# One transformer layer: forgetting attention, HGRN recurrence and paged cache

A Trainium2 kernel in raw Bass, and a series of changes to it. Each change is traced through the code, then its result is given.

The kernel runs a whole layer in phases; `phase_end` drains each compute engine and makes it wait until the other three have reached the same count. The weights of the numbered units arrive on SP's DMAs in two `w_raw` slots, ACT rounds them to a high part, DVE subtracts to get the low part, and `project` on PE adds three products of high and low parts into one of two PSUM accumulators. Units of work are numbered by `number`, and semaphores such as `w_lo_ready` and `unit_done` count units, and `acc_read` counts accumulator reads, so that a slot is reused only after its last reader. Attention and the HGRN recurrence run per group and per head in loops, with PE transposing and multiplying, ACT and DVE emptying PSUM, and Pool moving states, masks and cache pages. All cross-engine order comes from explicit semaphore waits.

## The inputs

The reference program's inputs, by name, type and shape:

~~~text
x_prompt: float32 [1, 1024, 1024]
x_sample: float32 [8, 8, 1024]
c_prompt: float32 [1, 1024]
c_sample: float32 [8, 1024]
cache_k: float32 [1, 80, 128, 8, 64]
cache_v: float32 [1, 80, 128, 8, 64]
cache_logf: float32 [1, 80, 128, 8]
state_hgrn: float32 [1, 8, 4, 128, 128]
page_table: int32 [8, 8]
ada_w: float32 [1, 1024, 6144]
ada_b: float32 [1, 6144]
norm_mix_pre: float32 [1, 1024]
norm_mix_post: float32 [1, 1024]
norm_mlp_pre: float32 [1, 1024]
norm_mlp_post: float32 [1, 1024]
w_in: float32 [1, 1024, 5640]
hgrn_lower_bounds: float32 [2, 512]
hgrn_onorm: float32 [1, 128]
fox_b_f: float32 [1, 8]
w_br_h: float32 [1, 512, 1024]
w_br_f: float32 [1, 512, 1024]
w_out: float32 [1, 1024, 1024]
w_mlp_up: float32 [1, 1024, 4096]
w_mlp_down: float32 [1, 4096, 1024]
~~~

## The kernel

This version passes the check below. Parts that the changes do not touch are left out, as marked.

~~~python
from contextlib import ExitStack
import concourse.bass as bass
from concourse import mybir
F32 = mybir.dt.float32
F32R = mybir.dt.float32r
BF16 = mybir.dt.bfloat16
I32 = mybir.dt.int32
ALU = mybir.AluOpType
ACT = mybir.ActivationFunctionType
AX = mybir.AxisListType.X
P = 128
NEG = -1e30
EPS = 1e-6
HG_CHUNK = 32
def build_layer(nc, x_prompt, x_sample, c_prompt, c_sample, cache_k, cache_v, cache_logf, state_hgrn, page_table,
                ada_w, ada_b, norm_mix_pre, norm_mix_post, norm_mlp_pre, norm_mlp_post, w_in, hgrn_lower_bounds,
                hgrn_onorm, fox_b_f, w_br_h, w_br_f, w_out, w_mlp_up, w_mlp_down,
                y_prompt, y_sample, k_prompt, v_prompt, logf_prompt, s_prompt, k_sample, v_sample, logf_sample,
                s_sample):
    _, L, D = x_prompt.shape
    NB, LS, _ = x_sample.shape
    TS = NB * LS
    T = L + TS
    KD = D // P
    NT = L // P
    _, NPHYS, PAGE, FH, DH = cache_k.shape
    NPG = page_table.shape[1]
    PAST = NPG * PAGE
    HH, DK, DV = state_hgrn.shape[2:]
    HW, FW = HH * DK, FH * DH
    FF = w_mlp_up.shape[2]
    NM = ada_w.shape[2] // P
    NC = 1 + NB
    G = FW // P
    CP = P // HG_CHUNK
    NCH = L // HG_CHUNK
    MB = 512
    NMB = FF // MB
    UT = MB // P
    assert (L, D, TS, PAGE, DK, DV, DH, KD, G, HH) == (1024, 1024, 64, P, P, P, 64, 8, 4, 4)
    O_HQ, O_HF, O_HI, O_HG = 0, HW, 2 * HW, 3 * HW
    O_FQ, O_FK, O_FV = 4 * HW, 4 * HW + FW, 4 * HW + 2 * FW
    O_FF = O_FV + FW
    O_MG = O_FF + FH
# ... lines 45 to 47 left out
    NV = V_L1 + HH
    U_FF, U_FOX, U_HG = 0, 1, 1 + 3 * G
    U_MG = U_HG + 4 * HH
    U_OUT = U_MG + 2 * KD
    U_MLP = U_OUT + KD
# ... lines 53 to 68 left out
    x1_dram = nc.dram_tensor("x1_scratch", [P, KD, T], F32, kind="Internal").ap()
    with ExitStack() as ctx:
        def sb(name, shape, dt=F32):
            return ctx.enter_context(nc.sbuf_tensor(name, shape, dt))
        def sem(name):
            return ctx.enter_context(nc.semaphore(name))
# ... lines 75 to 108 left out
        with nc.sbuf_tensor("mix", [P, G + HH, T], F32) as mix:
            pass
        u_hi, u_lo = sb("u_hi", [P, UT, T], F32R), sb("u_lo", [P, UT, T], F32R)
        WORK = 15360
        work = sb("work", [P, WORK])
        def cut(at, *shape, rows=P):
            n = 1
            for s in shape:
                n *= s
            assert at + n <= WORK
            v = work[0:rows, at:at + n]
            if len(shape) == 2:
                v = v.rearrange("p (a b) -> p a b", b=shape[1])
            if len(shape) == 3:
                v = v.rearrange("p (a b c) -> p a b c", b=shape[1], c=shape[2])
            return v
        psum = ctx.enter_context(nc.psum_tensor("psum", [P, 8 * 512], F32))
        def bank(i, a=0, b=512, rows=P):
            return psum[0:rows, 512 * i + a:512 * i + b]
        def acc(slot):
            return psum[:, 1536 * slot:1536 * slot + T]
        PIECES = [(0, 512), (512, 1024), (1024, T)]
# ... lines 131 to 138 left out
        ada_used, vecs_tr, vecs_copied, c_ready, mod_ready, mod_done = map(
            sem, ("ada_used", "vecs_tr", "vecs_copied", "c_ready", "mod_ready", "mod_done"))
        x_sumsq, x_ms, x_rstd, x_scaled, h_tr, h_raw, h_split = map(
            sem, ("x_sumsq", "x_ms", "x_rstd", "x_scaled", "h_tr", "h_raw", "h_split"))
        lf_tr, lf_exp, lf_abs, lf_ln, lf_min, lf_ready, lf_out_tr, lf_out_copied, lf_new_moved, d_ready = map(
            sem, ("lf_tr", "lf_exp", "lf_abs", "lf_ln", "lf_min", "lf_ready", "lf_out_tr", "lf_out_copied",
# ... lines 145 to 174 left out
        order = ("pe", "act", "dve", "pool")
        passed = {e: sem(f"waits_passed_{e}") for e in order + ("sp",)}
        def past_waits(eng, me):
            eng.sem_inc(passed[me], 1)
        def phase_end(eng, me, k):
            eng.drain().then_inc(done_of[me], 1)
            for o in order:
                if o != me:
                    eng.wait_ge(done_of[o], k)
        def split_hi(act, n, slot, landed):
            act.wait_ge(raw_landed[slot], landed)
            if not (isinstance(n, int) and n < 2):
                act.wait_ge(unit_done, n - 1)
            nc.scalar.activation(w_hi[:, slot, :], w_raw[:, slot, :], ACT.Copy).then_inc(w_hi_ready, 1)
        def split_lo(dve, n, slot):
            dve.wait_ge(w_hi_ready, n + 1)
            nc.vector.tensor_sub(w_lo[:, slot, :], w_raw[:, slot, :], w_hi[:, slot, :].bitcast(F32))\
                .then_inc(w_lo_ready, 1)
        def number(base, per, it, j):
            return base + j + per * it, (base + j) % 2, 16 * ((base + j) // 2 + 1) + 16 * (per // 2) * it
        def project(pe, n, slot, acc_no=None, acc_slot=None, acc_free=False):
            acc_no, acc_slot = (n, slot) if acc_no is None else (acc_no, acc_slot)
            hi, lo = h_hi, h_lo
            pe.wait_ge(w_lo_ready, n + 1)
            pe.wait_ge(w_hi_ready, n + 1)
            if not (acc_free or (isinstance(n, int) and n < 2)):
                pe.wait_ge(acc_read, acc_no - 1)
            out = acc(acc_slot)
            for k in range(KD):
                wh, wl = (w[:, slot, P * k:P * k + P] for w in (w_hi, w_lo))
                for w, m in ((wh, hi), (wh, lo), (wl, hi)):
                    for a, b in PIECES:
                        last = nc.tensor.matmul(out[:, a:b], w, m[:, k, a:b], start=(k == 0 and w is wh and m is hi),
                                                stop=(k == KD - 1 and w is wl))
            last.then_inc(unit_done, 1)
        ada_ring = [cut(4096 * i, 4096) for i in range(3)]
        xs_tile = cut(12288, 1024, rows=TS)
        h_tmp = [cut(13312, 512), cut(13824, 512)]
        junk = cut(14336, 1024)
        mix_tail = mix[:, :, :].rearrange("p a b -> p (a b)")[:, NT * 1024:]
# ... lines 215 to 226 left out
        probsT = [cut(fat + 4096, NT, P), cut(fat + 5120, NT, P)]
        f_otok = cut(fat + 6144, NT, P)
        scan_ones = cut(640 + 3 * T + L + L // 2, L, rows=TS)
        sK, sKT, sV = cut(0, NPG, FW), cut(4096, G, PAST), cut(8192, NPG, FW)
# ... lines 231 to 244 left out
        states = [cut(ring + P * i, P) for i in range(8)]
        a_mask = [cut(ring + 1024, P), cut(ring + 1152, P)]
        a_mask_s = cut(ring + 1280, TS, rows=TS)
        s_states = cut(ring + 1344, NB, DV)
# ... lines 249 to 267 left out
        def by_batch(ap):
            return ap.rearrange("p (b l) -> p b l", l=LS)
        def per_batch(v, d):
            return v[:, d, 1:NC].unsqueeze(2).broadcast_to([P, NB, LS])
        block = ctx.enter_context(nc.Block())
        @block.sync
        def _(sp):
            def rows(at, n, src):
                sp.dma_start(vec_rows[at:at + n, :], src).then_inc(vecs_landed, 16)
            rows(V_AB, NM, ada_b[0].rearrange("(k p) -> k p", p=P))
            rows(V_N1, KD, norm_mix_pre[0].rearrange("(k p) -> k p", p=P))
# ... lines 279 to 282 left out
            rows(V_L0, 2 * HH, hgrn_lower_bounds[0:2].rearrange("r (h p) -> (r h) p", p=P))
            sp.dma_start(c_rows[0:KD, :], c_prompt[0].rearrange("(k p) -> k p", p=P)).then_inc(vecs_landed, 16)
            sp.dma_start(c_rows[KD:NC * KD, :], c_sample.rearrange("b (k p) -> (b k) p", p=P))\
                .then_inc(vecs_landed, 16)
            sp.dma_start(fox_b[:, :], fox_b_f.rearrange("a h -> h a")).then_inc(vecs_landed, 16)
            for i in range(3):
                sp.dma_start(ada_ring[i].rearrange("p (k n) -> p k n", n=512), ada_v[:, :, 512 * i:512 * i + 512])\
                    .then_inc(ada_landed[i], 16)
            with sp.Fori(0, NM // 12 - 1) as it:
                for i in range(3):
                    sp.wait_ge(ada_used, 3 * it + i + 1)
                    sp.dma_start(ada_ring[i].rearrange("p (k n) -> p k n", n=512),
                                 ada_v[:, :, bass.ds((3 * it + (3 + i)) * 512, 512)]).then_inc(ada_landed[i], 16)
            def load(n, slot, src, width=P):
                if not (isinstance(n, int) and n < 2):
                    sp.wait_ge(w_lo_ready, n - 1)
                    if not isinstance(n, int):
                        past_waits(sp, "sp")
                sp.dma_start(w_raw[:, slot, :].rearrange("p (k n) -> p k n", n=width), src)\
                    .then_inc(raw_landed[slot], 16)
            load(U_FF, 0, w_in_v[:, :, O_FF:O_FF + P])
            for g in range(G):
                for j, off in enumerate((O_FK, O_FV, O_FQ)):
                    n, slot, _ = number(U_FOX, 0, 0, 3 * g + j)
                    load(n, slot, w_in_v[:, :, off + P * g:off + P * g + P])
            with sp.Fori(0, HH) as it:
                for j, off in enumerate((O_HF, O_HQ, O_HI, O_HG)):
                    n, slot, _ = number(U_HG, 4, it, j)
                    load(n, slot, w_in_v[:, :, bass.ds(it * P + off, P)])
            with sp.Fori(0, KD // 2) as it:
                for dd in range(2):
                    for j in range(2):
                        n, slot, _ = number(U_MG, 4, it, 2 * dd + j)
                        load(n, slot, w_in_v[:, :, bass.ds((2 * it + dd) * P + (O_MG + j * D), P)])
            with sp.Fori(0, KD // 2) as it:
                for j in range(2):
                    n, slot, _ = number(U_OUT, 2, it, j)
                    load(n, slot, w_out_v[:, :, bass.ds((2 * it + j) * P, P)])
            with sp.Fori(0, NMB) as it:
                for j in range(UT):
                    n, slot, _ = number(U_MLP, 2 * UT, it, j)
                    load(n, slot, w_up_v[:, :, bass.ds(it * MB + j * P, P)])
                for j in range(UT):
                    n, slot, _ = number(U_MLP, 2 * UT, it, UT + j)
                    load(n, slot, w_dn_v[:, bass.ds(it * UT, UT), 2 * P * j:2 * P * j + 2 * P], width=2 * P)
        @block.gpsimd
        def _(pool):
            pool.memset(ident[:, :], 0.0)
            pool.memset(causal_neg[:, :], 0.0)
            pool.memset(ones[:, :], 1.0)
            pool.memset(chunk_mask[:, :], 1.0)
            pool.memset(chunk_mask_s[:, :], 1.0)
            pool.memset(batch_mask[:, :], 1.0)
# ... lines 336 to 346 left out
            def keep(ap, base, pattern, mul, fill):
                pool.affine_select(out=ap, in_=ap, compare_op=ALU.is_ge, fill=fill, base=base, pattern=pattern,
                                   channel_multiplier=mul)
            def chunks_only(ap, n, c):
                v = ap.rearrange("p (a b) -> p a b", b=c)
                keep(ap, 0, [[1, n]], -1, 0.0)
                pool.drain()
                keep(v, 0, [[-c, n // c], [0, c]], 1, 0.0)
                pool.drain()
            chunks_only(chunk_mask[:, :], P, HG_CHUNK)
            chunks_only(chunk_mask_s[:, :], TS, LS)
            keep(batch_mask[:, :], 0, [[-LS, NB]], 1, 0.0)
# ... lines 359 to 396 left out
            phase_end(pool, "pool", 3)
            with pool.Fori(0, G // 2) as it:
                for gg in range(2):
                    g = 2 * it + gg
                    pool.wait_ge(acc_read, 6 * it + (U_FOX + 3 * gg + 3))
                    pool.tensor_copy(q_new[:, bass.ds(g, 1), :].rearrange("p a b -> p (a b)"), fqT[:, L:T])
                    pool.tensor_copy(k_new[:, bass.ds(g, 1), :].rearrange("p a b -> p (a b)"), fkT[:, L:T])
# ... lines 404 to 412 left out
            def load_pages(b, dst, src, landed):
                if not isinstance(b, int):
                    past_waits(pool, "pool")
                for g in range(NPG):
                    page = pool.value_load(pages[0:1, bass.ds(b * NPG + g, 1)], min_val=0, max_val=NPHYS - 1)
                    pool.dma_start(dst[:, g, :], src[bass.ds(page, 1), :, :].rearrange("a p n -> p (a n)"))\
                        .then_inc(landed, 16)
            load_pages(0, sK, ck_v, sk_landed)
            load_pages(0, sV, cv_v, sv_landed)
            with pool.Fori(1, NB) as b:
                pool.wait_ge(sk_tr, 8 * b)
                load_pages(b, sK, ck_v, sk_landed)
# ... lines 425 to 432 left out
            pool.memset(h_ms, 1.0)
            pool.memset(a_mask[0], 0.0)
            pool.memset(a_mask[1], 0.0)
            pool.memset(a_mask_s, 0.0)
            pool.drain().then_inc(hg_zeroed, 1)
            with pool.Fori(0, HH) as h:
                pool.dma_start(s_states, state_hgrn[0, :, bass.ds(h, 1), :, :].rearrange("b a k v -> k b (a v)"))\
                    .then_inc(s0_landed, 16)
                pool.wait_ge(hv_tr, h + 1)
                past_waits(pool, "pool")
                pool.memset(hV[:, 0:2 * CP * P], 0.0)
                pool.drain()
                pool.wait_ge(hv_copied, h + 1)
                for t in range(NT):
                    if t >= 2:
                        pool.wait_ge(ds_ready, NT * h + t - 1)
                    past_waits(pool, "pool")
                    for i in range(CP):
                        last = nc.gpsimd.tensor_copy(v_by_chunk[32 * i:32 * i + 32, t % 2, i, :],
                                                     h_vtok[32 * i:32 * i + 32, t, :])
                    pool.drain().then_inc(v_spread, 1)
                pool.wait_ge(hms_ready, h + 1)
                nc.gpsimd.tensor_tensor(h_ms, h_ms, half[:, :], ALU.pow).then_inc(hrstd, 1)
                pool.wait_ge(s_ready, NCH * h + NCH)
                past_waits(pool, "pool")
                pool.dma_start(s_prompt[0, 0, bass.ds(h, 1), :, :].rearrange("a k v -> k (a v)"), states[NCH % 8])\
                    .then_inc(state_stored, 16)
                pool.wait_ge(s_new_ready, h + 1)
                past_waits(pool, "pool")
                pool.dma_start(s_sample[0, :, bass.ds(h, 1), :, :].rearrange("b a k v -> k b (a v)"), s_states)\
                    .then_inc(state_stored, 16)
                pool.wait_ge(state_stored, 32 * h + 32)
            phase_end(pool, "pool", 6)
            def load_br(d, slot):
                v = br_raw[slot].rearrange("p (k n) -> p k n", n=P)
                pool.dma_start(v[:, 0:HH, :], w_bh_v[:, :, bass.ds(d * P, P)]).then_inc(br_landed[slot], 16)
                pool.dma_start(v[:, HH:HH + G, :], w_bf_v[:, :, bass.ds(d * P, P)]).then_inc(br_landed[slot], 16)
            load_br(0, 0)
            load_br(1, 1)
            with pool.Fori(0, KD // 2 - 1) as it:
                for dd in range(2):
                    pool.wait_ge(br_ready, 12 * it + (6 * dd + 6))
# ... lines 475 to 479 left out
            def rstd(k):
                pool.wait_ge(ms_ready, k)
                nc.gpsimd.tensor_tensor(stat[:, :], stat[:, :], half[:, :], ALU.pow).then_inc(rstd_ready, 1)
# ... lines 483 to 492 left out
            pool.drain()
            with pool.Fori(0, NMB) as it:
                for j in range(KD):
                    pool.wait_ge(down_copied, KD * it + j + 1)
# ... lines 497 to 499 left out
            def store_out(d):
                pool.wait_ge(fin_copied, d + 1)
                pool.dma_start(yp_v[:, :, P * d:P * d + P], out_tok[:, 0:NT, :]).then_inc(fin_stored, 16)
                pool.dma_start(ys_v[:, P * d:P * d + P], out_tok[0:TS, NT, :]).then_inc(fin_stored, 16)
# ... lines 504 to 515 left out
        def _(act):
            copy, ACTIVATE = nc.scalar.copy, nc.scalar.activation
            def hi(base, per, it, j):
                n, slot, landed = number(base, per, it, j)
                split_hi(act, n, slot, landed)
# ... lines 521 to 537 left out
            for i in range(2 * KD):
                d, half_no = i // 2, i % 2
                act.wait_ge(h_tr, i + 1)
                if i >= 2:
                    act.wait_ge(h_split, i - 1)
                ACTIVATE(h_tmp[i % 2], bank(i % 2), ACT.Identity, scale=pre1[:, d, 0:1], bias=mod[:, d, 0:1])
                act.drain()
                ACTIVATE(h_hi[:, d, 512 * half_no:512 * half_no + 512], h_tmp[i % 2], ACT.Copy).then_inc(h_raw, 1)
            phase_end(act, "act", 2)
            act.wait_ge(unit_done, 1)
# ... lines 548 to 637 left out
            for d in range(KD):
                ACTIVATE(h_hi[:, d, :], merged[:, d, :], ACT.Copy).then_inc(h_raw, 1)
            phase_end(act, "act", 7)
            with act.Fori(0, KD // 2) as it:
# ... lines 642 to 647 left out
            def norm_rows(k):
                act.wait_ge(rb_ready, k)
                ACTIVATE(rb, psum[:, 0:T], ACT.Copy).then_inc(rb_copied, 1)
            norm_rows(1)
            norm_rows(2)
            for d in range(KD):
                act.wait_ge(h2_scaled, d + 1)
                ACTIVATE(t1[d % 2][:, 0:L], t1[d % 2][:, 0:L], ACT.Identity, bias=mod[:, 3 * KD + d, 0:1])
                act.drain()
                ACTIVATE(h_hi[:, d, :], t1[d % 2], ACT.Copy).then_inc(h2_raw, 1)
            phase_end(act, "act", 8)
            def mlp_block(it, last=False):
                for j in range(UT):
                    hi(U_MLP, 2 * UT, it, j + 1)
# ... lines 662 to 666 left out
                for j in range(UT):
                    if not (last and j == UT - 1):
                        hi(U_MLP, 2 * UT, it, UT + j + 1)
                    n, slot, _ = number(U_MLP, 2 * UT, it, UT + j)
                    for i in range(2):
                        act.wait_ge(*((down_half, UT * it + j + 1), (unit_done, n + 1))[i])
                        act.wait_ge(down_free, KD * it + (2 * j + i + 1))
                        ACTIVATE(down[i], acc((U_MLP + i) % 2), ACT.Copy).then_inc(acc_read, 1)
                        act.drain().then_inc(down_copied, 1)
            with act.Fori(0, NMB - 1) as it:
                mlp_block(it)
            mlp_block(NMB - 1, last=True)
# ... lines 679 to 689 left out
        def _(dve):
            v = nc.vector
            def lo(base, per, it, j):
                n, slot, _ = number(base, per, it, j)
                split_lo(dve, n, slot)
            v.memset(stat[:, :], 1.0)
# ... lines 696 to 705 left out
            for t in range(NT):
                v.tensor_scalar(xall[:, t, :], xall[:, t, :], stat[:, t:t + 1], None, ALU.mult)
            v.tensor_scalar(xs_tile, xs_tile, stat[0:TS, NT:NT + 1], None, ALU.mult)
            dve.wait_ge(mod_ready, 1)
            v.tensor_tensor(mod[:, :, :], bank(5, 0, NM * NC).rearrange("p (m c) -> p m c", c=NC),
                            vec[:, V_AB:V_AB + NM].unsqueeze(2).broadcast_to([P, NM, NC]), ALU.add)
            dve.drain()
            def times_norm(dst, row, weight, plus_one):
                w = vec[:, weight:weight + KD].unsqueeze(2).broadcast_to([P, KD, NC])
                v.scalar_tensor_tensor(dst[:, :, :], mod[:, row * KD:row * KD + KD, :], 1.0 if plus_one else 0.0, w,
                                       ALU.add, ALU.mult)
            times_norm(pre1, 1, V_N1, True)
            times_norm(post1, 2, V_P1, False)
            times_norm(pre2, 4, V_N2, True)
            times_norm(post2, 5, V_P2, False)
            dve.drain().then_inc(mod_done, 1)
            phase_end(dve, "dve", 1)
            split_lo(dve, 0, 0)
            split_lo(dve, 1, 1)
            for i in range(2 * KD):
                d, c = i // 2, 512 * (i % 2)
                dve.wait_ge(h_raw, i + 1)
                v.tensor_sub(h_lo[:, d, c:c + 512], h_tmp[i % 2], h_hi[:, d, c:c + 512].bitcast(F32))\
                    .then_inc(h_split, 1)
            hs_tmp = junk[:, 0:KD * TS].rearrange("p (d b l) -> p d b l", b=NB, l=LS)
            dve.wait_ge(h_tr, 2 * KD + 1)
            v.tensor_tensor(hs_tmp, bank(2).rearrange("p (d b l) -> p d b l", b=NB, l=LS),
                            pre1[:, :, 1:NC].unsqueeze(3).broadcast_to([P, KD, NB, LS]), ALU.mult)
            dve.drain()
            v.tensor_tensor(hs_tmp, hs_tmp, mod[:, 0:KD, 1:NC].unsqueeze(3).broadcast_to([P, KD, NB, LS]), ALU.add)
            dve.drain()
            flat = junk[:, 0:KD * TS].rearrange("p (d t) -> p d t", t=TS)
            v.tensor_copy(h_hi[:, :, L:T], flat)
            dve.drain()
            v.tensor_sub(h_lo[:, :, L:T], flat, h_hi[:, :, L:T].bitcast(F32))
            phase_end(dve, "dve", 2)
            dve.wait_ge(lf_ln, 1)
            dve.wait_ge(ones_set, 1)
            v.tensor_scalar(lf_m, lf_T, 0.0, None, ALU.min)
            dve.drain()
            v.tensor_sub(lf_T, lf_m, lf_a)
            dve.drain().then_inc(lf_ready, 1)
            v.tensor_tensor_scan(lf_d, scan_ones[0:FH, :], lf_T[:, 0:L], 0.0, ALU.mult, ALU.add)
            dve.drain()
            for part in range(3):
                v.tensor_copy(lf_b, lf_d)
                dve.drain()
                v.tensor_sub(lf_d, lf_d, lf_b)
# ... lines 754 to 763 left out
            with dve.Fori(0, G // 2) as it:
                for gg in range(2):
                    g = 2 * it + gg
                    for j in range(3):
                        lo(U_FOX, 6, it, 3 * gg + j + 1)
                    for i, (src, dst) in enumerate((
                            (bank(2), f_vtok[:, 0:4, :].rearrange("p a b -> p (a b)")),
                            (bank(5), f_vtok[:, 4:8, :].rearrange("p a b -> p (a b)")),
# ... lines 772 to 777 left out
                    for a in range(18):
# ... lines 779 to 785 left out
                            dve.wait_ge(probs_tr, 16 * g + e + 1)
                            if e >= 2:
                                dve.wait_ge(pv_done, 16 * g + e - 1)
                            m = min(e % NT + 1, 4)
                            v.tensor_copy(probsT[e % 2][:, 0:m, :].rearrange("p a b -> p (a b)"),
                                          bank(2, 0, P * m)).then_inc(pt_low, 1)
                        o = a - 2
                        if o >= 0:
                            dve.wait_ge(pv_done, 16 * g + o + 1)
                            v.reciprocal(rinv[:, o % 2:o % 2 + 1], sums[:, o:o + 1])
                            dve.drain()
                            c = DH * (o // NT)
                            v.tensor_scalar(f_otok[:, o % NT, c:c + DH], bank(6 + o % 2, 0, DH),
                                            rinv[:, o % 2:o % 2 + 1], None, ALU.mult).then_inc(o_ready, 1)
                    dve.wait_ge(kv_stored, 32 * g + 32)
            phase_end(dve, "dve", 4)
            dve.wait_ge(sq_zeroed, 1)
            with dve.Fori(0, NB) as b:
                for i in range(2):
                    v.tensor_copy(sQ_own[64 * i:64 * i + 64, :, LS * i:LS * i + LS],
                                  q_new[64 * i:64 * i + 64, :, bass.ds(b * LS, LS)])
                v.tensor_copy(sPick, neg_pick_s[:, bass.ds(b, 1), :].rearrange("p a c -> p (a c)"))
                v.tensor_copy(sNeg, new_neg[:, bass.ds(b, 1), :].rearrange("p a k -> p (a k)"))
                dve.drain().then_inc(sq_ready, 1)
                for i in range(4):
# ... lines 811 to 817 left out
                dve.drain()
                v.tensor_scalar(sP, sP, rinv[0:TS, 0:1], None, ALU.mult).then_inc(sp_ready, 1)
                dve.wait_ge(sp_tr, b + 1)
                v.tensor_copy(sPT[:, 0:NPG, :].rearrange("p a b -> p (a b)"), bank(3))
# ... lines 822 to 830 left out
            def chunk_ends(ap, c):
                e = ap.rearrange("p (n c) -> p n c", c=c)[:, :, c - 1:c]
                return e.broadcast_to([P, ap.shape[1] // c, c])
            dve.wait_ge(hg_zeroed, 1)
            with dve.Fori(0, HH) as h:
# ... lines 836 to 857 left out
                lo(U_HG, 4, h, 4)
                for i, (src, dst) in enumerate((
                        (psum[:, 0:L], h_vtok[:, 0:NT, :].rearrange("p a b -> p (a b)")),
                        (bank(2, 0, P, rows=TS), h_vtok[0:TS, NT, :]))):
# ... lines 862 to 864 left out
                dve.wait_ge(hkd_tr, h + 1)
                v.tensor_copy(h_kdtok[:, 0:NT, :].rearrange("p a b -> p (a b)"), psum[:, 1536:1536 + L])
                v.tensor_copy(h_kdtok[0:TS, NT, :], bank(5, 0, P, rows=TS))
                dve.drain().then_inc(hkd_copied, 1)
                v.tensor_tensor(kd_by_b, h_kdtok[0:TS, NT, :].unsqueeze(1).broadcast_to([TS, NB, DK]),
                                batch_mask[:, :].unsqueeze(2).broadcast_to([TS, NB, DK]), ALU.mult)
                dve.drain().then_inc(masked_ready, 1)
                for t in range(NT):
                    dve.wait_ge(a_ready, (NT + 1) * h + t + 1)
                    if t >= 2:
                        dve.wait_ge(ho_ready, (NT + 1) * h + t - 1)
                    past_waits(dve, "dve")
                    v.copy_predicated(a_mask[t % 2], chunk_mask[:, :].bitcast(I32), bank(2 + t % 2, 0, P))\
                        .then_inc(a_masked, 1)
                    dve.wait_ge(ds_ready, NT * h + t + 1)
                    for i in range(CP):
                        c = CP * t + i
                        if c + 1 >= 8 and (c + 1) % CP == 0:
                            dve.wait_ge(ho_ready, (NT + 1) * h + (c - 7) // CP + 1)
                        end = HG_CHUNK * (c + 1) - 1
                        v.scalar_tensor_tensor(states[(c + 1) % 8], states[c % 8], hE[:, end:end + 1],
                                               bank(t % 2, P * i, P * i + P), ALU.mult, ALU.add)\
                            .then_inc(s_ready, 1)
                        dve.wait_ge(s_ready, NCH * h + c + 1)
                dve.wait_ge(a_ready, (NT + 1) * h + NT + 1)
                past_waits(dve, "dve")
                v.copy_predicated(a_mask_s, chunk_mask_s[:, :].bitcast(I32), bank(2, 0, TS, rows=TS))\
                    .then_inc(a_masked, 1)
                dve.wait_ge(sds_ready, h + 1)
# ... lines 894 to 902 left out
                v.tensor_tensor(h_otok[:, 0:NT, :], h_otok[:, 0:NT, :],
                                h_ms[:, 0:NT].unsqueeze(2).broadcast_to([P, NT, DV]), ALU.mult)
                v.tensor_scalar(h_otok[0:TS, NT, :], h_otok[0:TS, NT, :], h_ms[0:TS, NT:NT + 1], None, ALU.mult)
                dve.drain().then_inc(hn_ready, 1)
                dve.wait_ge(ho_tr, h + 1)
# ... lines 908 to 910 left out
            phase_end(dve, "dve", 6)
            with dve.Fori(0, KD // 2) as it:
                for dd in range(2):
                    d = 2 * it + dd
# ... lines 915 to 926 left out
            for d in range(KD):
                dve.wait_ge(h_raw, 2 * KD + d + 1)
                v.tensor_sub(h_lo[:, d, :], merged[:, d, :], h_hi[:, d, :].bitcast(F32))
            phase_end(dve, "dve", 7)
            v.memset(sq_sum, 0.0)
            dve.drain()
            def add_square(y):
                v.tensor_mul(sq, y, y)
                dve.drain()
                v.tensor_add(sq_sum, sq_sum, sq)
                dve.drain()
            def mean_square(k):
                dve.wait_ge(ss_tr, k)
                v.tensor_scalar(stat[:, 0:NT], bank(6, 0, NT), 1.0 / D, EPS, ALU.mult, ALU.add)
                v.tensor_scalar(stat[0:TS, NT:NT + 1], bank(6, NT, NT + 1, rows=TS), 1.0 / D, EPS, ALU.mult, ALU.add)
                dve.drain().then_inc(ms_ready, 1)
            def scaled(dst, y, m, d):
                v.scalar_tensor_tensor(dst[:, 0:L], y[:, 0:L], m[:, d, 0:1], rb[:, 0:L], ALU.mult, ALU.mult)
                v.tensor_mul(dst[:, L:T], y[:, L:T], rb[:, L:T])
                dve.drain()
                v.tensor_tensor(by_batch(dst[:, L:T]), by_batch(dst[:, L:T]), per_batch(m, d), ALU.mult)
                dve.drain()
# ... lines 949 to 977 left out
            phase_end(dve, "dve", 8)
            def mlp_block(it, last=False):
                for j in range(UT):
                    lo(U_MLP, 2 * UT, it, j + 1)
                    dve.wait_ge(relu_ready, UT * it + j + 1)
                    v.tensor_mul(usq, relu[j % 2], relu[j % 2])
                    dve.drain()
                    dve.wait_ge(u_hi_ready, UT * it + j + 1)
                    v.tensor_sub(u_lo[:, j, :], usq, u_hi[:, j, :].bitcast(F32))
                    dve.drain().then_inc(u_lo_ready, 1)
                for j in range(UT):
                    if not (last and j == UT - 1):
                        lo(U_MLP, 2 * UT, it, UT + j + 1)
# ... lines 991 to 1007 left out
        def _(pe):
# ... lines 1009 to 1016 left out
            c_cols = c_act[:, :].rearrange("p (c k) -> p k c", k=KD)
            with pe.Fori(0, NM // 12) as it:
                for i in range(3):
                    pe.wait_ge(ada_landed[i], 16 * it + 16)
# ... lines 1021 to 1030 left out
            for i in range(2 * KD):
                if i >= 2:
                    pe.wait_ge(h_raw, i - 1)
                for t in range(4):
                    tile = 4 * (i % 2) + t
# ... lines 1036 to 1038 left out
            phase_end(pe, "pe", 2)
            project(pe, U_FF, 0)
            pe.wait_ge(past_logf_landed, 16 * NB * NPG)
            for g in range(NPG):
                tr(psum[0:TS, 1536 + P * g:1536 + P * g + P],
                   past_lf[:, g, :, :].rearrange("p b h -> p (b h)"), ident[:, :])
            pe.drain().then_inc(lf_tr, 1)
            pe.wait_ge(lf_ready, 1)
            for t in range(NT + 1):
                r = P if t < NT else TS
                last = tr(bank(6, FH * t, FH * t + FH, rows=r), lf_T[:, P * t:P * t + r], ident[0:FH, 0:FH])
            last.then_inc(lf_out_tr, 1)
            phase_end(pe, "pe", 3)
            with pe.Fori(0, G // 2) as it:
                for gg in range(2):
                    g = 2 * it + gg
                    for j in range(3):
                        n, slot, _ = number(U_FOX, 6, it, 3 * gg + j)
                        project(pe, n, slot, acc_free=(j == 0))
                    pe.wait_ge(acc_read, 6 * it + (U_FOX + 3 * gg + 3))
                    def four(src, dst, first):
                        for t in range(4):
                            last = tr(bank(dst, P * t, P * t + P), src[:, P * (first + t):P * (first + t) + P],
                                      ident[:, :])
                        last.then_inc(tok_tr, 1)
                    four(fvT, 2, 0)
                    four(fvT, 5, 4)
                    tr(bank(6, 0, P, rows=TS), fvT[:, L:T], ident[:, :]).then_inc(tok_tr, 1)
                    four(fkT, 7, 0)
                    pe.wait_ge(tok_copied, 6 * g + 3)
                    past_waits(pe, "pe")
                    tr(bank(6, P, 2 * P, rows=TS), fkT[:, L:T], ident[:, :]).then_inc(tok_tr, 1)
                    four(fkT, 2, 4)
                    pe.wait_ge(tok_copied, 6 * g + 6)
                    for a in range(18):
                        if a < 16:
                            j, i = a // NT, a % NT
                            n = P * (i + 1)
                            rows = slice(64 * j, 64 * j + 64)
                            if a >= 2:
                                pe.wait_ge(probs_ready, 16 * g + a - 1)
                            base = 1536 * (a % 2)
                            for c in range(0, n, 512):
                                e = min(c + 512, n)
                                mm(psum[:, base + c:base + e], fqT[rows, P * i:P * i + P], fkT[rows, c:e], start=True,
                                   stop=False)
                                if e == n:
                                    mm(psum[:, base + n - P:base + n], ident_b[:, :], causal_neg[:, :], start=False,
                                       stop=False)
                                last = mm(psum[:, base + c:base + e],
                                          neg_pick[0:96, bass.ds(2 * g + j, 1), :].rearrange("p a b -> p (a b)"),
                                          d_parts[:, c:e], start=False, stop=True)
                            last.then_inc(scores_ready, 1)
                        e = a - 1
                        if 0 <= e < 16:
                            pe.wait_ge(probs_ready, 16 * g + e + 1)
                            if e >= 1:
                                pe.wait_ge(pt_low, 16 * g + e)
                            if e >= 5 and (e - 1) // NT >= 0:
                                done = (e // NT) * 4 + max(0, e % NT - 4)
                                if done:
# ... lines 1100 to 1105 left out
                        if o >= 0:
# ... lines 1107 to 1111 left out
                            for kb in range(o % NT + 1):
                                last = mm(bank(6 + o % 2, 0, DH), probsT[o % 2][:, kb, :],
                                          f_vtok[:, kb, DH * (o // NT):DH * (o // NT) + DH], start=(kb == 0),
                                          stop=(kb == o % NT))
                            last.then_inc(pv_done, 1)
                    pe.wait_ge(o_ready, 16 * g + 16)
                    for i in range(2):
                        for t in range(4):
                            last = tr(bank((2, 5)[i], P * t, P * t + P), f_otok[:, 4 * i + t, :], ident[:, :])
                        last.then_inc(o_tr, 1)
                    pe.wait_ge(o_copied, 2 * g + 2)
            phase_end(pe, "pe", 4)
            with pe.Fori(0, NB) as b:
                pe.wait_ge(sk_landed, 16 * NPG * b + 16 * NPG)
                for i in range(8):
# ... lines 1127 to 1145 left out
                pe.wait_ge(sp_ready, b + 1)
                past_waits(pe, "pe")
                for t in range(NPG):
                    tr(bank(3, TS * t, TS * t + TS), sP[:, P * t:P * t + P], ident[0:TS, 0:TS])
# ... lines 1150 to 1162 left out
            with pe.Fori(0, HH) as h:
# ... lines 1164 to 1210 left out
                pe.wait_ge(ho_copied, (NT + 1) * h + NT - 1)
                past_waits(pe, "pe")
                mm(bank(4, 0, P, rows=TS), a_mask_s, h_vtok[0:TS, NT, :], start=True, stop=False)
                for b in range(NB):
# ... lines 1215 to 1307 left out
_INS = ['x_prompt', 'x_sample', 'c_prompt', 'c_sample', 'cache_k', 'cache_v', 'cache_logf', 'state_hgrn', 'page_table',
        'ada_w', 'ada_b', 'norm_mix_pre', 'norm_mix_post', 'norm_mlp_pre', 'norm_mlp_post', 'w_in',
        'hgrn_lower_bounds', 'hgrn_onorm', 'fox_b_f', 'w_br_h', 'w_br_f', 'w_out', 'w_mlp_up', 'w_mlp_down']
def kernel(**inputs):
# ... lines 1312 to 1321 left out
    for name in _INS:
        a = _np.ascontiguousarray(inputs[name])
        arrays[f"in_{name}"] = a
        args.append(nc.dram_tensor(f"in_{name}", a.shape, _mybir.dt.from_np(a.dtype), kind="ExternalInput").ap())
    for i, shape in enumerate(outs):
        args.append(nc.dram_tensor(f"out_{i}", tuple(shape), F32, kind="ExternalOutput").ap())
# ... lines 1328 to 1331 left out
~~~

## The check

Each version is built for the chip and then run in the instruction-level simulator with its race detector on. The run must end, and the outputs must be finite and agree with the reference within bounds. A version can fail by a data race (a PSUM bank conflict among them), a semaphore race, a deadlock, NaN or inf, wrong values, a read of memory that it has not written, or a refusal by the build. The simulator fills memory that was never written with NaN and refuses most reads of bytes that still belong to an earlier tile.

## Change 1, to the kernel above

~~~diff
--- before.py
+++ after.py
@@ -1054,7 +1054,7 @@
                     g = 2 * it + gg
                     for j in range(3):
                         n, slot, _ = number(U_FOX, 6, it, 3 * gg + j)
-                        project(pe, n, slot, acc_free=(j == 0))
+                        project(pe, n, slot)
                     pe.wait_ge(acc_read, 6 * it + (U_FOX + 3 * gg + 3))
                     def four(src, dst, first):
                         for t in range(4):
@@ -1066,7 +1066,6 @@
                     tr(bank(6, 0, P, rows=TS), fvT[:, L:T], ident[:, :]).then_inc(tok_tr, 1)
                     four(fkT, 7, 0)
                     pe.wait_ge(tok_copied, 6 * g + 3)
-                    past_waits(pe, "pe")
                     tr(bank(6, P, 2 * P, rows=TS), fkT[:, L:T], ident[:, :]).then_inc(tok_tr, 1)
                     four(fkT, 2, 4)
                     pe.wait_ge(tok_copied, 6 * g + 6)
~~~

The change makes the `j == 0` call of `project` in the `U_FOX` loop wait on `acc_read` like the others, and removes the `past_waits(pe, "pe")` after the `tok_copied` wait. Two things are to be checked: whether `acc_read` reaches `acc_no - 1` before each such call without needing later PE work, and whether the transpose into `bank(6, P, 2 * P)` starts only after `tok_copied` reaches `6 * g + 3`.

For j = 0, `number(U_FOX, 6, it, 3 * gg + j)` gives n = 1 + 6·it + 3·gg, so `pe.wait_ge(acc_read, acc_no - 1)` asks for 6·it + 3·gg. The very first call asks for 0. At gg = 1, PE has passed `pe.wait_ge(acc_read, 6 * it + (U_FOX + 3 * gg + 3))` with gg = 0, a count of 6·it + 4 against the 6·it + 3 now asked. At gg = 0 of a later trip, the previous trip's gg = 1 line asked for 6·it + 1 against 6·it. Each added wait is met on arrival and needs no later PE work.

The removed `past_waits` is `eng.sem_inc(passed[me], 1)`, an increment that holds nothing back, and no printed line waits on `passed`. `pe.wait_ge(tok_copied, 6 * g + 3)` still stands in PE's stream ahead of `tr(bank(6, P, 2 * P, rows=TS), ...)`. The Trainium skill's page "TensorE: Matmul & The Clock Gate" says that only weight loads are pulled ahead, while matmuls keep program order, and a PE transpose is a matmul. The PSUM write therefore stays behind the wait.

Verdict: it passes the check.

Result: the version passed the check.

## Change 2, to the kernel above

~~~diff
--- before.py
+++ after.py
@@ -738,6 +738,11 @@
             v.tensor_copy(h_hi[:, :, L:T], flat)
             dve.drain()
             v.tensor_sub(h_lo[:, :, L:T], flat, h_hi[:, :, L:T].bitcast(F32))
+            for i in range(2 * KD):
+                d, c = i // 2, 512 * (i % 2)
+                dve.wait_ge(h_raw, i + 1)
+                v.tensor_sub(h_lo[:, d, c:c + 512], h_tmp[i % 2], h_hi[:, d, c:c + 512].bitcast(F32))\
+                    .then_inc(h_split, 1)
             phase_end(dve, "dve", 2)
             dve.wait_ge(lf_ln, 1)
             dve.wait_ge(ones_set, 1)
@@ -795,7 +800,7 @@
                             v.reciprocal(rinv[:, o % 2:o % 2 + 1], sums[:, o:o + 1])
                             dve.drain()
                             c = DH * (o // NT)
-                            v.tensor_scalar(f_otok[:, o % NT, c:c + DH], bank(6 + o % 2, 0, DH),
+                            v.tensor_scalar(f_otok[:, o % NT, c:c + DH], bank(6, DH * (o % 2), DH * (o % 2) + DH),
                                             rinv[:, o % 2:o % 2 + 1], None, ALU.mult).then_inc(o_ready, 1)
                     dve.wait_ge(kv_stored, 32 * g + 32)
             phase_end(dve, "dve", 4)
@@ -874,7 +879,7 @@
                     if t >= 2:
                         dve.wait_ge(ho_ready, (NT + 1) * h + t - 1)
                     past_waits(dve, "dve")
-                    v.copy_predicated(a_mask[t % 2], chunk_mask[:, :].bitcast(I32), bank(2 + t % 2, 0, P))\
+                    v.copy_predicated(a_mask[t % 2], chunk_mask[:, :].bitcast(I32), bank(6 + t % 2, 0, P))\
                         .then_inc(a_masked, 1)
                     dve.wait_ge(ds_ready, NT * h + t + 1)
                     for i in range(CP):
~~~

The change adds a second `h_lo` subtraction loop on DVE, reads the `f_otok` source from two column ranges of bank 6, and reads the `a_mask` source from `bank(6 + t % 2, 0, P)`. Two things are to be checked: whether `h_tmp[i % 2]` holds the half matching `h_hi` at each added subtraction, and whether PE leaves result `o` in the columns that the `f_otok` scaling reads.

The existing subtraction loop ends with `dve.wait_ge(h_raw, i + 1)` at i = 15, so ACT has finished all 16 halves. `h_tmp[0]` then holds half 14 and `h_tmp[1]` half 15. The added loop at i = 0 subtracts half 0 of `h_hi` from half 14, and `h_lo` becomes wrong for i = 0 to 13. Every operand there is written memory, so this fault shows only when outputs are compared.

PE writes result o with `mm(bank(6 + o % 2, 0, DH), ...)`, so o = 1 lands in bank 7, columns 0 to 63. DVE, behind `dve.wait_ge(pv_done, 16 * g + o + 1)`, now reads bank 6, columns 64 to 127, on 128 partitions.

In those columns `tr(bank(6, 0, P, rows=TS), fvT[:, L:T], ident[:, :])` filled partitions 0 to 63. The `lf_T` transposes reach partitions 64 to 127 only in columns 0 to 63. By the printed lines half the operand is unwritten PSUM, read at o = 1 of the first group, before the `copy_predicated` of phase 6. A chip would scale stale bytes into `f_otok`.

Verdict: it reads memory that it has not written, or goes out of bounds.

Result: the version read memory that it had not written, or went out of bounds.

~~~text
RuntimeError: Attempt to read data for psum tensor psum (id: 1) accessed memory that's partially uninitialized
~~~

## Change 3, on top of change 1

~~~diff
--- before.py
+++ after.py
@@ -192,12 +192,12 @@
                 .then_inc(w_lo_ready, 1)
         def number(base, per, it, j):
             return base + j + per * it, (base + j) % 2, 16 * ((base + j) // 2 + 1) + 16 * (per // 2) * it
-        def project(pe, n, slot, acc_no=None, acc_slot=None, acc_free=False):
+        def project(pe, n, slot, acc_no=None, acc_slot=None):
             acc_no, acc_slot = (n, slot) if acc_no is None else (acc_no, acc_slot)
             hi, lo = h_hi, h_lo
             pe.wait_ge(w_lo_ready, n + 1)
             pe.wait_ge(w_hi_ready, n + 1)
-            if not (acc_free or (isinstance(n, int) and n < 2)):
+            if not (isinstance(n, int) and n < 2):
                 pe.wait_ge(acc_read, acc_no - 1)
             out = acc(acc_slot)
             for k in range(KD):
@@ -301,10 +301,11 @@
                 sp.dma_start(w_raw[:, slot, :].rearrange("p (k n) -> p k n", n=width), src)\
                     .then_inc(raw_landed[slot], 16)
             load(U_FF, 0, w_in_v[:, :, O_FF:O_FF + P])
-            for g in range(G):
-                for j, off in enumerate((O_FK, O_FV, O_FQ)):
-                    n, slot, _ = number(U_FOX, 0, 0, 3 * g + j)
-                    load(n, slot, w_in_v[:, :, off + P * g:off + P * g + P])
+            with sp.Fori(0, G // 2) as it:
+                for gg in range(2):
+                    for j, off in enumerate((O_FK, O_FV, O_FQ)):
+                        n, slot, _ = number(U_FOX, 6, it, 3 * gg + j)
+                        load(n, slot, w_in_v[:, :, bass.ds((2 * it + gg) * P + off, P)])
             with sp.Fori(0, HH) as it:
                 for j, off in enumerate((O_HF, O_HQ, O_HI, O_HG)):
                     n, slot, _ = number(U_HG, 4, it, j)
@@ -1066,6 +1067,7 @@
                     tr(bank(6, 0, P, rows=TS), fvT[:, L:T], ident[:, :]).then_inc(tok_tr, 1)
                     four(fkT, 7, 0)
                     pe.wait_ge(tok_copied, 6 * g + 3)
+                    past_waits(pe, "pe")
                     tr(bank(6, P, 2 * P, rows=TS), fkT[:, L:T], ident[:, :]).then_inc(tok_tr, 1)
                     four(fkT, 2, 4)
                     pe.wait_ge(tok_copied, 6 * g + 6)
~~~

The change removes the `acc_free` parameter from `project`, rolls the `U_FOX` weight loads into an `sp.Fori` loop, and puts `past_waits(pe, "pe")` back after the `tok_copied` wait. Two things are to be checked: whether every looped `load` keeps the slot, order and `w_in_v` columns its consumers expect, and whether its `w_lo_ready` wait protects `w_raw` in every iteration, the first included.

With it and gg each 0 or 1, g = 2·it + gg runs from 0 to 3, and `number(U_FOX, 6, it, 3 * gg + j)` gives n = 1 + 3·g + j, units 1 to 12 in order. Slot `(base + j) % 2` runs 1, 0, 1, 0, 1, 0 in each trip, and six loads per trip keep it equal to n modulo 2. PE takes its slot from the identical call. The columns start at `(2 * it + gg) * P + off`, which is `off + P * g`, for `O_FK`, `O_FV`, `O_FQ` in turn. Slot, order and columns are kept.

`load` now sees a non-int n and issues `sp.wait_ge(w_lo_ready, n - 1)` for every unit, before `sp.dma_start` in SP's stream. For n = 1 it asks for 0, and slot 1 has no earlier load, since `load(U_FF, 0, ...)` filled slot 0. For n = 2 it asks for 1, unit 0's split, and for n = 12 it asks for 11. Count n − 1 includes unit n − 2, the slot's previous user. `split_lo` itself waits on `w_hi_ready`, so ACT's and DVE's reads of `w_raw` are both finished.

Verdict: it passes the check.

Result: the version passed the check.

## Change 4, on top of change 3

~~~diff
--- before.py
+++ after.py
@@ -192,12 +192,12 @@
                 .then_inc(w_lo_ready, 1)
         def number(base, per, it, j):
             return base + j + per * it, (base + j) % 2, 16 * ((base + j) // 2 + 1) + 16 * (per // 2) * it
-        def project(pe, n, slot, acc_no=None, acc_slot=None):
+        def project(pe, n, slot, acc_no=None, acc_slot=None, acc_free=False):
             acc_no, acc_slot = (n, slot) if acc_no is None else (acc_no, acc_slot)
             hi, lo = h_hi, h_lo
             pe.wait_ge(w_lo_ready, n + 1)
             pe.wait_ge(w_hi_ready, n + 1)
-            if not (isinstance(n, int) and n < 2):
+            if not (acc_free or (isinstance(n, int) and n < 2)):
                 pe.wait_ge(acc_read, acc_no - 1)
             out = acc(acc_slot)
             for k in range(KD):
@@ -1055,7 +1055,7 @@
                     g = 2 * it + gg
                     for j in range(3):
                         n, slot, _ = number(U_FOX, 6, it, 3 * gg + j)
-                        project(pe, n, slot)
+                        project(pe, n, slot, acc_free=(j == 0))
                     pe.wait_ge(acc_read, 6 * it + (U_FOX + 3 * gg + 3))
                     def four(src, dst, first):
                         for t in range(4):
~~~

The change gives `project` its `acc_free` parameter again and passes `acc_free=(j == 0)` in the `U_FOX` loop, so that call skips the `acc_read` wait. Two things are to be checked: whether PE's earlier waits ensure that `acc(acc_slot)` has been read out before each later group's first projection, and whether all phase 3 reads of that PSUM region have finished before the very first one.

Group g = 2·it + gg starts with n = 1 + 3·g, and the skipped line would ask `acc_read` for 3·g. In group g − 1, PE passed `pe.wait_ge(acc_read, 6 * it + (U_FOX + 3 * gg + 3))`, which equals 3·(g − 1) + 4 = 3·g + 1. That covers unit n − 2, the previous projection in the same accumulator. PE then reused these banks for scores and transposes. Its waits for `probs_ready` up to 16·g' + 16, `o_ready` at 16·g' + 16 and `o_copied` at 2·g' + 2, where g' = g − 1 is that group's own index, come before the next group. The accumulator is free each time.

The very first call has n = 1 and slot 1, columns 1536 to 2623. The skipped wait would ask for 0, so it ordered nothing. In phase 3 PE transposed `past_lf` into columns from 1536. `phase_end(pe, "pe", 3)` makes PE wait for `done_of[o]` at 3 for ACT, DVE and Pool, and each of them increments its `done_of` from `eng.drain()`. All phase 3 reads are finished before the first matmul.

Verdict: it passes the check.

Result: the version passed the check.
